# A change to a kernel

A Trainium2 kernel in raw Bass. Each change is traced through the code before it is run; then its result is given, and at the end why.

## The inputs

From the reference program:

~~~python
D_MODEL = 1024
BATCH = 1
SEQ = 4096
DEPTH = 1
HEAD_DIM = 64
ROT_DIM = HEAD_DIM // 4
ROPE_THETA = 500000.0
BLOCK = 128
N_MEM = 256
D_MIX = D_MODEL
C_HEADS = 4
C_W = C_HEADS * HEAD_DIM
A_Q_HEADS = (D_MIX - C_W) // (2 * HEAD_DIM)
A_KV_HEADS = 2
A_GROUP = A_Q_HEADS // A_KV_HEADS
A_W = A_Q_HEADS * HEAD_DIM
A_KV_W = A_KV_HEADS * HEAD_DIM
A_WINDOW = 128
B_HEADS = A_Q_HEADS
B_W = B_HEADS * HEAD_DIM
B_CONFIGS = ((128, 1), (512, 4), (2048, 16))
RMS_EPS = 1e-6
IN_WIDTHS = (A_W, A_KV_W, A_KV_W, A_W,
             B_W, B_W, B_W, B_W,
             C_W, C_W)
D_IN = sum(IN_WIDTHS)
IN_SPLITS = tuple(int(s) for s in np.cumsum(IN_WIDTHS)[:-1])
kernel_name = "hybrid_swa_sink_dilated_memxattn_layer"
_drawn_inputs = setup_inputs
def setup_inputs(seed: int = 0) -> dict:
    key = jax.random.key(seed)
    ks = jax.random.split(key, 10)
    f32 = jnp.float32
    x = jax.random.normal(ks[0], (BATCH, SEQ, D_MODEL), f32)
    mem = jax.random.normal(ks[1], (BATCH, N_MEM, D_MODEL), f32)
    pre_norm = 1.0 + 0.02 * jax.random.normal(ks[2], (DEPTH, D_MODEL), f32)
    w_in = jax.random.normal(ks[3], (DEPTH, D_MODEL, D_IN), f32) * D_MODEL ** -0.5
    sink_a = 0.5 * jax.random.normal(ks[4], (DEPTH, A_Q_HEADS), f32)
    mem_norm = 1.0 + 0.02 * jax.random.normal(ks[5], (DEPTH, D_MODEL), f32)
    w_mem_kv = jax.random.normal(ks[6], (DEPTH, D_MODEL, 2 * C_W), f32) * D_MODEL ** -0.5
    w_out = jax.random.normal(ks[7], (DEPTH, D_MIX, D_MODEL), f32) * D_MIX ** -0.5
    post_norm = 1.0 + 0.02 * jax.random.normal(ks[8], (DEPTH, D_MODEL), f32)
    return {"x": x, "mem": mem, "pre_norm": pre_norm, "w_in": w_in,
            "sink_a": sink_a, "mem_norm": mem_norm, "w_mem_kv": w_mem_kv,
            "w_out": w_out, "post_norm": post_norm}
def setup_inputs(seed=0):
    import zlib
    import numpy as np
    out = dict(_drawn_inputs(seed))
    spreads = {}
    factors = {'sink_a': 8.0, 'mem_norm': 5.989, 'post_norm': 4.222}
    for name, (base, spread) in spreads.items():
        noise = np.random.default_rng([zlib.crc32(name.encode()), seed]).standard_normal(out[name].shape)
        drawn = base * np.exp(spread * noise) if base else spread * noise
        out[name] = __import__('jax').numpy.asarray(drawn.astype(out[name].dtype))
    for name, factor in factors.items():
        out[name] = (out[name] * factor).astype(out[name].dtype)
    return out
~~~

## The kernel

This version passes the check below. Parts that the changes do not touch are left out, as marked.

~~~python
import itertools
from collections import namedtuple
from contextlib import ExitStack
import concourse.bass as bass
from concourse import mybir
F32 = mybir.dt.float32
F32R = mybir.dt.float32r
ALU = mybir.AluOpType
ACT = mybir.ActivationFunctionType
P = 128
D = 1024
KD = D // P
SEQ = 4096
NMEM = 256
HD = 64
CHUNK = 512
HALF = SEQ // 2
NCH = HALF // CHUNK
# ... lines 19 to 25 left out
MEM_TILES = (20, 21)
QK_ROWS = 1536
# ... lines 28 to 34 stand in the diff
    with ExitStack() as ctx:
        sb = lambda n, s, d=F32: ctx.enter_context(nc.sbuf_tensor("p_" + n, s, d))
        sem = lambda n: ctx.enter_context(nc.semaphore("p_" + n))
# ... lines 38 to 40 left out
        KH = KD // 2
        NJ = 7
        NP = len(PAIRS)
# ... lines 44 to 72 left out
        ps_t = ctx.enter_context(nc.psum_tensor("p_ps_t", [P, 2, CHUNK], F32))
# ... lines 74 to 79 left out
        mem = m_all[:, 0:2 * D].rearrange("p (t d) -> p t d", d=D)
# ... lines 81 to 105 left out
        def number(g, j):
            return NJ * g + (FIRST.index(j) if g == 0 else j)
# ... lines 108 to 188 left out
        def slots(body, first=0):
# ... lines 190 to 870 left out
    by = q[:, 0, :].rearrange("p (r a) -> p r a", a=P)
# ... lines 872 to 875 left out
def natural_queries(nc, q, place, copied):
    by = q[:, 0, :].rearrange("p (r a) -> p r a", a=P)
    nc.gpsimd.tensor_copy(q[:, place, :].rearrange("p (b r a) -> p b r a", r=16, a=8),
                          by.rearrange("p r (b a) -> p b r a", a=8)).then_inc(copied, 1)
def by_residue(k):
    return k.rearrange("p (r a) -> p r a", r=16)
def named(**things):
    return namedtuple("Named", list(things))(**things)
class Unit:
    def __init__(self, kind, q, k, keys, tiles, out, column):
        self.kind = kind
        self.q, self.k, self.keys = q, k, keys
        self.tiles, self.out, self.column = tiles, out, column
def units_of(kind, s):
    def far(r):
        return Unit("r16", r, r, 256 if s else 128, [("v16", 0, r), ("v16", 1, r)][0 if s else 0:2 if s else 1], r % 4, r)
# ... lines 892 to 898 stand in the diff
        n = 16 * s + b
        tiles = [("v1", m // 16, m % 16) for m in (n - 1, n) if m >= 0]
        return Unit("r1", b, n, P * len(tiles), tiles, b % 4, (32 if kind == "B" else 0) + b)
# ... lines 902 to 913 left out
    place, at = {"r16": lambda: (0, u.q), "r4": lambda: (1, 4 * u.q[1] + u.q[0]),
                 "r1": lambda: (2 if s is None else 1 + s, u.q), "mem": lambda: (s, u.q)}[u.kind]()
    return q[:, place, at * P:(at + 1) * P]
def keys_of(k, u):
    if u.kind == "mem":
        return k
    by = by_residue(k)
# ... lines 921 to 926 left out
def place_of(bank, u):
    if u.kind in ("r16", "mem"):
        return bank[:, u.out * P:(u.out + 1) * P]
    by = bank.rearrange("p (r a) -> p r a", a=32)
    if u.kind == "r4":
        return by[:, 4 * u.out:4 * u.out + 4, :].rearrange("p i (b a) -> p b i a", a=8)
# ... lines 933 to 940 stand in the diff
    PLANS = [units_of(kind, s) for s in range(2)]
    FLAT = [[u for g in plan for u in g] for plan in PLANS]
    NU = len(FLAT[0])
    NP = NU // 2
    NG = len(PLANS[0])
# ... lines 946 to 952 stand in the diff
    bank_of = []
    at = 0
# ... lines 955 to 960 left out
    def ge(eng, sem, value):
        if not isinstance(value, int) or value > 0:
            eng.wait_ge(sem, value)
    sem = lambda n: ctx.enter_context(nc.semaphore(kind + "_" + n))
    q, k_hi, k_lo, v, pT, ident = buf.q, buf.k_hi, buf.k_lo, buf.v, buf.pT, buf.ident
# ... lines 966 to 985 stand in the diff
    gate_loaded = [sem(f"y_free_gate_loaded{b}") for b in range(2)]
    y_stored = [sem("y_stored0"), buf.last_stored if kind == "C" else sem("y_stored1")]
    mask_loaded = sem("mask_loaded") if prev else None
    scores_ready, max_ready, sums_ready = sem("scores_ready"), sem("max_ready"), sem("sums_ready")
    weighted, turned, turned_copied = sem("weighted"), sem("turned"), sem("turned_copied")
# ... lines 991 to 1002 stand in the diff
    def number(phase):
        return phase[0] * 2 + phase[1]
    def copied_by(p):
        return COPIES * p + (1 if kind == "B" else 0)
    TOTAL = 2 * heads * NP
    def loads(sp):
# ... lines 1009 to 1038 left out
        def load_k(h, s, parts=("hi", "lo")):
# ... lines 1040 to 1080 left out
        def load_gate(h, s):
            if h > 0:
                sp.wait_ge(y_stored[s], 32 * h)
            elif prev:
                sp.wait_ge(prev.y_stored[s], 32 * prev.heads)
            for g in range(2):
                sp.dma_start(gate[g * HD:(g + 1) * HD, s, :], stored_half(sc["gate"], h, s, g)).then_inc(gate_loaded[s], 16)
        def load_mask():
            sp.wait_ge(prev.max_ready, prev.TOTAL - prev.NP + 8)
            sp.dma_start(buf.masks["B16"], io["maskA"]).then_inc(mask_loaded, 16)
        def store(h, s):
            sp.wait_ge(done_sem, (h * 2 + s) * NC + NC)
# ... lines 1093 to 1109 stand in the diff
    def natural_part(p, g):
        return (q[:, 1 + p % 2, g * CHUNK:(g + 1) * CHUNK].rearrange("p (b r a) -> p b r a", r=16, a=8),
                by_residue(q[:, 0, :])[:, :, 32 * g:32 * g + 32].rearrange("p r (b a) -> p b r a", a=8).bitcast(F32))
    def tensor_parts(pe):
        def scores(phase, slot):
            h, s = phase
            n = number(phase) * NP + slot
            if slot == 0:
                p = number(phase)
                if kind == "C":
                    pe.wait_ge(q_loaded[s], 32 * h + 32)
# ... lines 1121 to 1142 left out
            if prev and isinstance(h, int) and h + s == 0 and slot < NS:
                if slot < prev.NS:
                    pe.wait_ge(prev.max_ready, prev.TOTAL - prev.NS + 1 + slot)
                if slot == 3 and prev.kind == "B":
                    pe.wait_ge(prev.coef_ready, prev.phases)
# ... lines 1148 to 1151 left out
            for j in range(2):
                u = FLAT[s][2 * slot + j]
                out = ps_s[:, slot % NS, j, 2 * P - u.keys:]
                w = queries_of(q, u, {"B": None, "A": s, "C": number(phase) % 3}[kind])
# ... lines 1156 to 1178 stand in the diff
            if e == 0:
                if kind == "C":
                    pe.wait_ge(v_loaded[0], 16 * heads)
                elif kind == "A":
# ... lines 1183 to 1189 left out
            first = 2 * e in first_of
# ... lines 1191 to 1198 left out
            for at in range(2):
                for j in range(2):
# ... lines 1201 to 1205 left out
                    tile += 2 * h if kind == "C" else 0
                    last = nc.tensor.matmul(place_of(ps_o[j * HD:(j + 1) * HD, bank % 2, :], u),
# ... lines 1208 to 1211 left out
        def turn(phase, e):
# ... lines 1213 to 1215 left out
            if prev and isinstance(p, int) and p == 0 and e < 2:
                pe.wait_ge(prev.turned_copied, prev.TOTAL + e - 1)
            ge(pe, turned_copied, p * NP + e - 1)
            for j in range(2):
                u = FLAT[s][2 * e + j]
                for at in range(2 - len(u.tiles), 2):
# ... lines 1222 to 1228 stand in the diff
            dve.wait_ge(coef_ready, 1)
        C1 = 1 if kind == "A" else 0
        def scores(phase, slot):
# ... lines 1232 to 1234 left out
            dve.wait_ge(scores_ready, n + 1)
            if prev and isinstance(h, int) and h == 0:
                dve.wait_ge(prev.turned, prev.TOTAL - (1 - s) * prev.NP - NP + slot + 1)
# ... lines 1238 to 1241 left out
            for j in range(2):
                u = FLAT[s][2 * slot + j]
                a = 2 * P - u.keys
                start = sink[:, 1, h:h + 1] if kind == "A" else 3e38
# ... lines 1246 to 1252 stand in the diff
            if (slot, place) == (1, 0):
# ... lines 1254 to 1347 stand in the diff
        def finish_rest(phase, d):
            if kind == "B" and last_of.get(d, -1) >= MERGED:
                c = last_of[d] - MERGED
                add_far(c, 1).then_inc(bank_read, 1)
        def add_far(c, g):
            bank = ps_o[:, (MERGED + c) % 2, :].rearrange("p (u r a) -> p u r a", u=4, a=32)
            far = y16.rearrange("p (u r) a -> p u r a", u=2)
            whole = summed.rearrange("p u (r a) -> p u r a", a=32)
            rows = slice(g * HD, (g + 1) * HD)
            for of in range(2):
                last = nc.vector.tensor_tensor(
# ... lines 1359 to 1361 left out
        def finish_bank(phase, d, c):
# ... lines 1363 to 1368 left out
            if kind == "C":
                by = gate[:, s, c * CHUNK:(c + 1) * CHUNK]
            else:
                by = gate[:, s, :].rearrange("p (r a) -> p r a", a=HD)[:, :, 32 * c:32 * c + 32]
                bank = bank.rearrange("p (u r a) -> p u r a", u=4, a=32)
                by = by.rearrange("p (u r) a -> p u r a", u=4)
# ... lines 1375 to 1378 left out
            else:
                nc.vector.tensor_tensor(by, bank, by, ALU.mult).then_inc(bank_read, 1)
        def gated(phase, d):
            if kind != "B" or last_of.get(d, -1) < MERGED:
                return
            h, s = phase
            c = last_of[d] - MERGED
# ... lines 1386 to 1392 stand in the diff
            p = number(phase)
            act.wait_ge(max_ready, p * NP + slot + 1)
            for j in range(2):
# ... lines 1396 to 1412 stand in the diff
            p = number(phase)
            act.wait_ge(turned, p * NP + e + 1)
            if prev and isinstance(p, int) and p == 0 and e < 4:
                act.wait_ge(prev.values_done, prev.TOTAL + e - 3)
            ge(act, values_done, p * NP + e - 3)
            a = [2 * P - FLAT[s][2 * e + j].keys for j in range(2)]
            if a[0] == a[1]:
                nc.scalar.activation(pT[:, e % 4, :, a[0]:], ps_t[:, e % 2, :, a[0]:],
                                     ACT.Copy).then_inc(turned_copied, 1)
            else:
                nc.scalar.activation(pT[:, e % 4, 0, a[0]:], ps_t[:, e % 2, 0, a[0]:], ACT.Copy)
                nc.scalar.activation(pT[:, e % 4, 1, a[1]:], ps_t[:, e % 2, 1, a[1]:],
                                     ACT.Copy).then_inc(turned_copied, 1)
        def keep(phase, d):
            if not 0 <= last_of.get(d, -1) < MERGED:
                return
            p, g = number(phase), last_of[d]
            act.wait_ge(values_done, p * NP + d + 1)
# ... lines 1431 to 1458 stand in the diff
        sp.dma_start(ahead.yT[:, b, k:k + 4, :], sc["y"][k * P:(k + 4) * P, bass.ts(i, n)].rearrange(
            "(k p) n -> p k n", p=P)).then_inc(ahead.y_loaded[b], 16)
def attend_stage(nc, io, sc, early, probs, ahead):
    with ExitStack() as ctx:
        sb = lambda n, shape, d=F32: ctx.enter_context(nc.sbuf_tensor("a_" + n, shape, d))
        NU = B_UNITS
        sb("early_places", [P, 3 * HALF + 2 * SEQ + FIXED])
        buf = named(
            early=early, last_stored=ahead.last_stored,
            q=early.q,
            k_hi=early.k_hi, k_lo=early.k_lo,
            v={n: sb(n, [P, 2, 16, HD]) for n in ("v16", "v4", "v1")},
# ... lines 1471 to 1481 stand in the diff
        CONSTS = 16 * (3 + len(MASKS))
        groups = []
        for kind in "BAC":
            groups.append(head_group(nc, io, sc, kind, buf, ctx, groups[-1] if groups else None))
        def slots_of(a, c, b, d):
# ... lines 1487 to 1491 left out
            keep = c.g.TAIL if a else 0
# ... lines 1493 to 1505 left out
        def tensor_round(a, c, b, d):
            for i, slot in enumerate(slots_of(a, c, b, d)):
                for v in slot.new:
                    a.parts.scores(a.phase, v)
                if slot.pair:
# ... lines 1511 to 1517 stand in the diff
        def vector_round(a, c, b, d):
            for i, slot in enumerate(slots_of(a, c, b, d)):
                if c:
                    c.parts.exchange(c.phase, i, 0)
                if slot.ahead:
                    x, e = slot.ahead
                    x.parts.scale(x.phase, e)
                if c:
# ... lines 1526 to 1533 stand in the diff
                if slot.four_before:
                    x, e = slot.four_before
                    x.parts.finish_rest(x.phase, e)
                if slot.five_before:
                    x, e = slot.five_before
# ... lines 1539 to 1544 stand in the diff
                    c.parts.exchange(c.phase, i)
                if slot.pair:
                    x, e = slot.pair
                    x.parts.copy(x.phase, e)
                if slot.three_before:
                    x, e = slot.three_before
# ... lines 1551 to 1558 stand in the diff
                parts = parts_of(g)
                for h, s in itertools.product(range(g.heads), range(2)):
                    a = named(g=g, parts=parts, phase=(h, s))
                    round_(a, c, b, d)
                    c, b, d = a, c, b
            round_(None, c, b, d)
        with nc.Block() as block:
            @block.sync
            def _(sp):
                for b in range(4):
                    sp.wait_ge(early.a_stored[b], early.stored[b])
                B, A, C = (g.loads(sp) for g in groups)
# ... lines 1571 to 1664 left out
            def _(pool):
                B, A, C = groups
                half = KD // 2
                def load_sum(n):
                    pool.wait_ge(A.scores_ready, 6 * A.NP)
                    pool.dma_start(ahead.w_sums[n], sc["w_sums"][n * P:(n + 1) * P, :].rearrange(
                        "p (k n) -> p k n", n=CHUNK)).then_inc(ahead.w_sums_moved, 16)
                def load_w(n):
                    pool.wait_ge(B.done_sem, B.phases * NC)
# ... lines 1674 to 1679 stand in the diff
                for n in range(3):
                    pool.wait_ge(C.done_sem, (1 + n) * NC)
                    load_w(n)
                for g in (B, A):
                    for b in range(2):
                        pool.wait_ge(g.y_stored[b], 32 * g.heads)
                pool.wait_ge(C.y_stored[0], 32 * C.heads)
def finish_stage(nc, io, sc, out, ahead):
    with ExitStack() as ctx:
        sb = lambda n, s, d=F32: ctx.enter_context(nc.sbuf_tensor("f_" + n, s, d))
        sem = lambda n: ctx.enter_context(nc.semaphore("f_" + n))
        TW, KH = 256, KD // 2
# ... lines 1692 to 1760 left out
        with nc.Block() as block:
# ... lines 1762 to 1803 left out
                def copy(i, b):
                    act.wait_ge(multiplied, NM * i + 1)
                    if late(i):
                        act.wait_ge(lower_ready, i - 1)
                    nc.scalar.activation(v[:, b, :], ps[:, b, 0, :], ACT.Copy).then_inc(copied, 1)
# ... lines 1809 to 1923 left out
            def _(pe):
                def pair(i, b):
                    for n, j in enumerate(order(i)):
# ... lines 1927 to 1934 left out
                        for k in range(KH):
                            nc.tensor.matmul(bank, y_hi[:, j, k, :], w_hi_at(j, k), start=j < 4 and k == 0, stop=False, skip_group_check=True)
                            nc.tensor.matmul(bank, y_hi[:, j, k, :], w_lo_at(j, k), start=False, stop=False, skip_group_check=True)
                            last = nc.tensor.matmul(bank, y_lo[:, j, k, :], w_hi_at(j, k), start=False, stop=k == KH - 1,
                                                    skip_group_check=True)
                        last.then_inc(multiplied, 1)
# ... lines 1941 to 1945 left out
def build(nc, io, out):
    scratch = lambda n, s, d=F32: nc.dram_tensor("scratch_" + n, s, d, kind="Internal").ap()
    sc = {
        "qk_hi": scratch("qk_hi", [QK_ROWS, SEQ]), "qk_lo": scratch("qk_lo", [QK_ROWS, SEQ]), "w_s": scratch("w_s", [len(PAIRS), 4, P, CHUNK]),
# ... lines 1950 to 1955 stand in the diff
        with ExitStack() as places:
            places.enter_context(nc.sbuf_tensor("probs0", [P, 2 * SEQ], F32))
# ... lines 1958 to 1961 left out
            k_hi, k_lo = (places.enter_context(nc.sbuf_tensor(n, [P, SEQ], F32R)) for n in ("k_hi", "k_lo"))
            fixed = places.enter_context(nc.sbuf_tensor("fixed", [P, FIXED], F32))
            places.enter_context(nc.sbuf_tensor("far_and_middle_values", [P, SEQ], F32))
            w0_hi = places.enter_context(nc.sbuf_tensor("w0_hi", [P, KD // 2, CHUNK], F32R))
        with ExitStack() as places:
            places.enter_context(nc.sbuf_tensor("probs_and_q", [P, 3 * SEQ * 2 + 3 * HALF], F32))
            w_sums = [places.enter_context(nc.sbuf_tensor(f"w_sum{n}", [P, KD // 2, CHUNK], F32)) for n in range(1, 5)]
        at = list(itertools.accumulate([P] + [2 * P] * len(MASKS) + [SEL]))
        consts = named(ident=fixed[:, 0:P], masks={kind: fixed[:, at[i]:at[i + 1]] for i, kind in enumerate(MASKS)},
                       sel=fixed[:, at[3]:at[4]], sink=fixed[:, at[4]:at[4] + 12].rearrange("p (a n) -> p a n", a=2))
        early = named(later_keys=later_keys, consts=consts, consts_loaded=sem("consts_loaded"), q=q, k_hi=k_hi, k_lo=k_lo, q_loaded=sem("q_loaded"), q_copied=sem("q_copied"), k_loaded=[sem(f"k_loaded{s}") for s in range(2)],
                      a_stored=[sem(f"a_stored{b}") for b in range(4)], stored=[])
        sem = lambda n: ctx.enter_context(nc.semaphore("f_" + n))
        differences = named(w_loaded=sem("w_loaded"), w_made=sem("w_made"), w_sums_moved=sem("w_sums_moved"))
        project_stage(nc, io, sc, early, differences)
        probs = ctx.enter_context(nc.sbuf_tensor("probs", [P, 2, B_UNITS, 2 * P], F32))
# ... lines 1978 to 2001 left out
    half, row, a = np.arange(2)[:, None, None], np.arange(16)[None, :, None], np.arange(P)[None, None, :]
# ... lines 2003 to 2005 left out
def constants():
    import numpy as np
    rot = HD // 4
    inv = (np.float32(500000.0) ** (-np.arange(0, rot, 2, dtype=np.float32) / np.float32(rot))).astype(np.float32)
# ... lines 2010 to 2019 left out
    def mask(q, k, inclusive):
        q, k = q[:, None], k[None, :]
# ... lines 2022 to 2029 stand in the diff
            "sel": sel, "ident": np.eye(P, dtype=np.float32)}
def channels(kind, n):
    def group(part, heads):
        first = [h * HD if h < 8 else 1024 + (h - 8) * HD for h in heads]
# ... lines 2034 to 2040 left out
    if kind == "P":
        parts = ((1, 0), (2, 0), (3, 0), (1, 1), (2, 1), (3, 1))[2 * n:2 * n + 2]
        return [group(part, range(8 * i, 8 * i + 8)) for part, i in parts]
    return [tile({"C": MEM_TILES, "V": V_TILES, "G": GATE_TILES}[kind][2 * n + t]) for t in range(2)]
# ... lines 2045 to 2065 left out
~~~

## The check

Each version is built for the chip and then run in the instruction-level simulator with its race detector on. The run must end, and the outputs must be finite and agree with the reference within bounds. A version can fail by a data race, a semaphore race, a deadlock, NaN or inf, wrong values, a read of memory that it has not written, or a refusal by the build. The simulator fills memory that was never written with NaN and refuses most reads of bytes that still belong to an earlier tile.

## Change 1, to the kernel above

~~~diff
--- before.py
+++ after.py
@@ -28,7 +28,7 @@
 QA, KA, QB, KB, QC = 0, 384, 512, 896, 1280
 B_UNITS = 48
 MASKS = ("B16", "B4", "B1")
-SEL = 28 + NCH * P
+SEL = 24
 FIXED = 12 * P
 SWAP = [*range(8, 16), *range(8), *range(24, 32), *range(16, 24)]
 def project_stage(nc, io, sc, early, ahead):
@@ -892,7 +892,7 @@
     def middle(c, r):
         n = NCH * s + c
         tiles = [("v4", m // NCH, (m % NCH) * 4 + r) for m in (n - 1, n) if m >= 0]
-        return Unit("r4", (c, r), (n, r), P * len(tiles), tiles, r, 16 + 4 * c + r)
+        return Unit("r4", (c, r), (n, r), P * len(tiles), tiles, r, 16 + 4 * r + c)
     def near(b):
         if kind == "C":
             return Unit("mem", b, 0, 2 * P, [("v1", 0, 0), ("v1", 0, 1)], b % 4, b)
@@ -933,8 +933,6 @@
     return by[:, :, 8 * u.out:8 * u.out + 8]
 def head_group(nc, io, sc, kind, buf, ctx, prev):
     heads = {"A": 6, "B": 6, "C": 4}[kind]
-    Q_SLOTS = {1: 0, 3: 1, 5: 2, 7: 3}
-    N_SLOTS = {2: 0, 4: 1, 6: 2, 8: 3}
     Q_ORDER = {8: 1, 9: 2, 10: 3, 11: 4}
     q_row = {"A": QA, "B": QB, "C": QC}[kind]
     y_row = {"A": 0, "B": 384, "C": 768}[kind]
@@ -946,7 +944,7 @@
     EARLY = 13 if kind == "B" else 1
     COPIES = {"B": 4, "A": 4, "C": 0}[kind]
     NS = 3 if kind == "B" else 4
-    TAIL = 18 if kind == "B" else 4
+    TAIL = 14 if kind == "B" else 4
     kinds_v = {"A": ["v1"], "B": ["v16", "v4", "v1"], "C": ["v1"]}[kind]
     last_of = {}
     first_of = {}
@@ -966,20 +964,19 @@
     if kind == "C":
         k_hi, k_lo = (buf.v["v4"][:, i, :, :].rearrange("p t n -> p (t n)").bitcast(F32R) for i in range(2))
         v = {"v1": v["v16"]}
-    probs, stat, coef, work = (buf.probs[:, :, B_UNITS - NU:, :], buf.stat[:, :, :, 0:NU], buf.coef[:, :, 0:NU],
+    probs, stat, coef, work = (buf.probs[:, :, B_UNITS - NU:, :], buf.stat, buf.coef[:, :, 0:NU],
                                buf.work[:, :, 0:NU])
     sink, sel, moved = buf.sink, buf.sel, buf.moved
     masks = {"A": {"r1": buf.masks["B16"]}, "C": {"mem": buf.masks["B4"]},
              "B": {"r16": buf.masks["B16"], "r4": buf.masks["B4"], "r1": buf.masks["B1"]}}[kind]
-    gate, picked = buf.gate, buf.picked
+    gate, middles = buf.gate, buf.middles
     y16, summed = buf.probs[:, 0, 0:8, 0:P], buf.probs[:, 0, 8:12, 0:P]
-    sel16, col16, col4 = sel[:, 0:8], sel[:, 8:24], sel[:, 24:28]
-    group4 = sel[:, 28:].rearrange("p (b n) -> p b n", n=P)
+    sel16, col16 = sel[:, 0:8], sel[:, 8:24]
     ps_s, ps_t, ps_o, ps_x = buf.ps_s, buf.ps_t, buf.ps_o, buf.ps_s[:, 3, :, :].rearrange("p a n -> p (a n)")
     q_loaded = [sem(f"q_loaded{s}") for s in range(2)] if kind == "C" else sem("q_loaded")
     q_copied = buf.early.q_copied if kind == "B" else sem("q_copied") if kind == "A" else None
     natural_copied = sem("natural_copied") if kind == "B" else None
-    k_loaded = [[sem(f"k_loaded{i}{s}") for s in range(2)] for i in range(2)]
+    k_loaded = [[sem(f"k_loaded{i}{s}") for s in range({"A": 2, "B": 2 - 2 * i, "C": 1 - i}[kind])] for i in range(2)]
     later_keys = buf.early.later_keys
     v_loaded = [sem(f"v_loaded{s}") for s in range(2)]
     far_v_loaded = [sem(f"far_v_loaded{s}") for s in range(2)] if kind == "B" else None
@@ -991,12 +988,21 @@
     values_done = sem("values_done")
     bank_read = sem("bank_read")
     coef_ready = sem("coef_ready")
-    step, exps_ready = sem("step"), sem("exps_ready")
+    step, exps_ready = (sem("step"), sem("exps_ready")) if kind != "C" else (None, None)
     if kind == "B":
         kept, y_ready, shifted = sem("kept"), sem("y_ready"), sem("shifted")
         spread, gathered, spread_back, gathered_back = sem("spread"), sem("gathered"), sem("spread_back"), sem("gathered_back")
+        weights_ready, middle_stored, middle_loaded, middle_back = (sem(n) for n in (
+            "weights_ready", "middle_stored", "middle_loaded", "middle_back"))
     done_sem = y_ready if kind == "B" else bank_read
-    DVE_STEPS = 8 if kind == "B" else 1
+    DVE_STEPS = 5
+    def stat_of(s, x, u):
+        n = {"r16": lambda: 16 * x + u.q, "r4": lambda: 32 + 8 * u.q[1] + 4 * x + u.q[0],
+             "r1": lambda: (64 if kind == "B" else 0) + 16 * x + u.q, "mem": lambda: 16 * x + u.q}[u.kind]()
+        return stat[:, s, n:n + 1]
+    def near_stat(s, x):
+        first = (64 if kind == "B" else 0) + 16 * x
+        return stat[:, s, first:first + 16]
     def stored_half(of, h, s, g):
         at = s * HALF + g * HALF // 2
         return of[bass.ds(y_row + h * HD, HD), at:at + HALF // 2]
@@ -1093,17 +1099,6 @@
             for g in range(2):
                 sp.dma_start(stored_half(sc["y"], h, s, g), gate[g * HD:(g + 1) * HD, s, :]).then_inc(y_stored[s], 16)
         return named(store=store, q=load_q, k=load_k, v=load_v, gate=load_gate, mask=load_mask, memory=load_memory)
-    def copy_natural(eng, phase, slot, copy):
-        n = number(phase)
-        for p, first in ((0, 1), (1, 10)) if n == 0 else ((n + 1, 2),):
-            if first <= slot < first + 2 and p < 2 * heads:
-                if slot == first:
-                    eng.wait_ge(q_loaded, 32 * p + 32)
-                    if p < 2:
-                        eng.wait_ge(prev.scores_ready, prev.TOTAL)
-                    else:
-                        eng.wait_ge(scores_ready, (p - 1) * NP)
-                copy(p, slot - first)
     def natural_piece(g):
         return (q[:, 2, g * CHUNK:(g + 1) * CHUNK].rearrange("p (b r a) -> p b r a", r=16, a=8),
                 by_residue(q[:, 0, :])[:, :, 32 * g:32 * g + 32].rearrange("p r (b a) -> p b r a", a=8))
@@ -1156,23 +1151,16 @@
                 nc.tensor.matmul(out, w, keys_of(keys_hi, u), start=True, stop=False)
                 last = nc.tensor.matmul(out, w, keys_of(keys_lo, u), start=False, stop=True)
             last.then_inc(scores_ready, 1)
-        def exchange(phase, slot):
-            p, s = number(phase), phase[1]
-            if kind == "B" and slot == 4:
-                pe.wait_ge(spread, p + 1)
+        def gather(phase, slot):
+            if kind == "B" and slot == 11:
+                pe.wait_ge(spread, number(phase) + 1)
                 for x in range(2):
-                    nc.tensor.matmul(ps_x[:, 16 * x:16 * x + 16], moved[:, x, :], col16, start=True, stop=True)
-                for b in range(NCH):
-                    last = nc.tensor.matmul(ps_x[:, 128 + 32 * b:160 + 32 * b].rearrange("p (x n) -> p x n", x=2), group4[:, b, :],
-                                            stat[:, s, :, 16:32], start=True, stop=True)
+                    last = nc.tensor.matmul(ps_x[:, 16 * x:16 * x + 16], moved[:, x, :], col16, start=True, stop=True)
                 last.then_inc(gathered, 1)
-            if kind == "B" and slot == 13:
-                pe.wait_ge(spread_back, p + 1)
-                nc.tensor.matmul(ps_x[:, 64:80], moved[:, 2, :], col16, start=True, stop=True)
-                for r in range(NCH):
-                    last = nc.tensor.matmul(ps_x[:, 256 + 16 * r:272 + 16 * r], group4[:, r, :], work[:, 7, 16:32],
-                                            start=True, stop=True)
-                last.then_inc(gathered_back, 1)
+        def give_back(phase, slot):
+            if kind == "B" and slot == 7:
+                pe.wait_ge(spread_back, number(phase) + 1)
+                nc.tensor.matmul(ps_x[:, 64:80], moved[:, 2, :], col16, start=True, stop=True).then_inc(gathered_back, 1)
         def times_values(phase, e):
             h, s = phase
             p = number(phase)
@@ -1222,7 +1210,7 @@
                     last = nc.tensor.transpose(ps_t[:, e % 2, j, at * P:(at + 1) * P],
                                                probs[:, s, 2 * e + j, at * P:(at + 1) * P], ident[:])
             last.then_inc(turned, 1)
-        return named(scores=scores, exchange=exchange, turn=turn, times_values=times_values)
+        return named(scores=scores, gather=gather, give_back=give_back, turn=turn, times_values=times_values)
     def vector_parts(dve):
         if kind == "A":
             nc.vector.tensor_scalar(sink[:, 1, :], sink[:, 0, :], -1.0, None, ALU.mult).then_inc(coef_ready, 1)
@@ -1246,7 +1234,7 @@
                 last = nc.vector.tensor_tensor_reduce(
                     out=probs[:, s, 2 * slot + j, a:], in0=ps_s[:, slot % NS, j, a:], in1=masks[u.kind][:, a:],
                     scale=-SCALE, scalar=start, op0=ALU.add, op1=ALU.min,
-                    accum_out=stat[:, s, 0, u.column:u.column + 1])
+                    accum_out=stat_of(s, 0, u))
             last.then_inc(max_ready, 1)
         def inverse(phase, slot, place):
             p, s = number(phase), phase[1]
@@ -1254,94 +1242,77 @@
                 dve.wait_ge(sums_ready, p * NP + NP)
                 if kind == "A":
                     dve.wait_ge(exps_ready, p + 1)
-                    nc.vector.tensor_tensor(work[:, 1, :], work[:, 0, :], stat[:, s, 1, :], ALU.add).then_inc(step, 1)
+                    nc.vector.tensor_tensor(work[:, 1, :], work[:, 0, :], near_stat(s, 1), ALU.add).then_inc(step, 1)
                     dve.wait_ge(step, p + 1)
-                nc.vector.reciprocal(coef[:, s, :], work[:, 1, :] if kind == "A" else stat[:, s, 1, :]).then_inc(coef_ready, 1)
+                nc.vector.reciprocal(coef[:, s, :], work[:, 1, :] if kind == "A" else near_stat(s, 1)).then_inc(coef_ready, 1)
         def exchange(phase, slot, place):
             p, s = number(phase), phase[1]
             at = (slot, place)
             done = p * DVE_STEPS
-            m1 = stat[:, s, 0, 32:48]
-            x = ps_x[:, 0:64].rearrange("p (a x n) -> p a x n", a=2, x=2)
+            far = ps_x[:, 0:32].rearrange("p (x b) -> p x b", x=2)
+            middle = middles.rearrange("p (b x c) -> p x c b", x=2, c=NCH)
+            by_chunk = lambda of: of.rearrange("p (c b) -> p c b", b=NCH)
             low, ex, inv = work[:, 1, 0:16], work[:, 3, :], work[:, 6, 0:16]
             if at == (1, 2):
+                dve.wait_ge(max_ready, p * NP + NP)
+                dve.wait_ge(gathered, p + 1)
+                nc.vector.tensor_tensor(work[:, 0, 0:16], far[:, 0, :], near_stat(s, 0), ALU.min).then_inc(step, 1)
+            if at == (2, 0):
+                dve.wait_ge(step, done + 1)
+                dve.wait_ge(middle_loaded, 64 * p + 64)
+                nc.vector.tensor_tensor(by_chunk(low), middle[:, 0, :, :], by_chunk(work[:, 0, 0:16]), ALU.min).then_inc(step, 1)
+            if at == (2, 1):
+                dve.wait_ge(step, done + 2)
+                nc.vector.tensor_tensor(work[:, 2, 0:16], low, far[:, 0, :], ALU.subtract)
+                nc.vector.tensor_tensor(by_chunk(work[:, 2, 16:32]), by_chunk(low), middle[:, 0, :, :], ALU.subtract)
+                nc.vector.tensor_tensor(work[:, 2, 32:48], low, near_stat(s, 0), ALU.subtract).then_inc(shifted, 1)
+            if at == (4, 0):
+                dve.wait_ge(exps_ready, p + 1)
                 dve.wait_ge(sums_ready, p * NP + NP)
-                nc.vector.tensor_tensor(moved[:, 0:2, :].rearrange("p x (r a) -> p x r a", a=8),
-                                        stat[:, s, :, 0:16].unsqueeze(3).broadcast_to([P, 2, 16, 8]),
-                                        sel16.unsqueeze(1).unsqueeze(1).broadcast_to([P, 2, 16, 8]), ALU.mult).then_inc(spread, 1)
-            if at == (5, 2):
-                dve.wait_ge(gathered, p + 1)
-                nc.vector.tensor_tensor(picked[:, 0:128].rearrange("p (n r) -> p n r", r=NCH),
-                                        ps_x[:, 128:256].rearrange("p (n r) -> p n r", r=NCH),
-                                        col4.unsqueeze(1).broadcast_to([P, 32, NCH]), ALU.mult).then_inc(step, 1)
-                nc.vector.tensor_tensor(work[:, 0, 0:16], x[:, 0, 0, :], m1, ALU.min).then_inc(step, 1)
-            if at == (6, 0):
-                dve.wait_ge(step, done + 1)
-                nc.vector.reduce_sum(ps_x[:, 32:64].rearrange("p (n b) -> p b n", b=NCH),
-                                     picked[:, 0:128].rearrange("p (b n r) -> p b n r", b=NCH, r=NCH),
-                                     mybir.AxisListType.X).then_inc(step, 1)
-            if at == (6, 1):
+                nc.vector.tensor_tensor(work[:, 4, 0:16], ex[:, 0:16], far[:, 1, :], ALU.mult)
+                nc.vector.tensor_tensor(by_chunk(work[:, 4, 16:32]), by_chunk(ex[:, 16:32]), middle[:, 1, :, :], ALU.mult)
+                nc.vector.tensor_tensor(work[:, 4, 32:48], ex[:, 32:48], near_stat(s, 1), ALU.mult).then_inc(step, 1)
+            if at == (4, 1):
                 dve.wait_ge(step, done + 3)
-                nc.vector.tensor_tensor(low, x[:, 1, 0, :], work[:, 0, 0:16], ALU.min).then_inc(step, 1)
-            if at == (6, 2):
-                dve.wait_ge(step, done + 4)
-                nc.vector.tensor_tensor(work[:, 2, 0:32].rearrange("p (a n) -> p a n", a=2),
-                                        low.unsqueeze(1).broadcast_to([P, 2, 16]), x[:, :, 0, :], ALU.subtract)
-                nc.vector.tensor_tensor(work[:, 2, 32:48], low, m1, ALU.subtract).then_inc(shifted, 1)
-            if at == (9, 0):
-                dve.wait_ge(exps_ready, p + 1)
-                nc.vector.tensor_tensor(work[:, 4, 0:32].rearrange("p (a n) -> p a n", a=2),
-                                        ex[:, 0:32].rearrange("p (a n) -> p a n", a=2), x[:, :, 1, :], ALU.mult)
-                nc.vector.tensor_tensor(work[:, 4, 32:48], ex[:, 32:48], stat[:, s, 1, 32:48], ALU.mult).then_inc(step, 1)
-            if at == (9, 1):
-                dve.wait_ge(step, done + 5)
                 nc.vector.reduce_sum(work[:, 5, 0:16], work[:, 4, :].rearrange("p (a n) -> p n a", a=3),
                                      mybir.AxisListType.X).then_inc(step, 1)
-            if at == (9, 2):
-                dve.wait_ge(step, done + 6)
+            if at == (4, 2):
+                dve.wait_ge(step, done + 4)
                 nc.vector.reciprocal(inv, work[:, 5, 0:16]).then_inc(step, 1)
-            if at == (10, 0):
-                dve.wait_ge(step, done + 7)
+            if at == (5, 0):
+                dve.wait_ge(step, done + 5)
+                nc.vector.tensor_tensor(work[:, 7, 0:16], ex[:, 0:16], inv, ALU.mult)
+                nc.vector.tensor_tensor(work[:, 7, 16:32].rearrange("p (b c) -> p c b", c=NCH), by_chunk(ex[:, 16:32]),
+                                        by_chunk(inv), ALU.mult).then_inc(weights_ready, 1)
                 nc.vector.tensor_tensor(coef[:, s, 32:48], ex[:, 32:48], inv, ALU.mult)
-                nc.vector.tensor_tensor(work[:, 7, 0:32].rearrange("p (a n) -> p a n", a=2),
-                                        ex[:, 0:32].rearrange("p (a n) -> p a n", a=2),
-                                        inv.unsqueeze(1).broadcast_to([P, 2, 16]), ALU.mult).then_inc(shifted, 1)
-            if at == (10, 1):
-                dve.wait_ge(shifted, 2 * p + 2)
+            if at == (5, 1):
+                dve.wait_ge(weights_ready, p + 1)
                 nc.vector.tensor_tensor(moved[:, 2, :].rearrange("p (n a) -> p n a", a=8),
                                         work[:, 7, 0:16].unsqueeze(2).broadcast_to([P, 16, 8]),
                                         sel16.unsqueeze(1).broadcast_to([P, 16, 8]), ALU.mult).then_inc(spread_back, 1)
-            if at == (14, 0):
+            if at == (9, 0):
                 dve.wait_ge(gathered_back, p + 1)
-                nc.vector.tensor_tensor(picked[:, 0:64].rearrange("p (n b) -> p n b", b=NCH),
-                                        ps_x[:, 256:320].rearrange("p (n b) -> p n b", b=NCH),
-                                        col4.unsqueeze(1).broadcast_to([P, 16, NCH]), ALU.mult).then_inc(step, 1)
-                nc.vector.tensor_copy(coef[:, s, 0:16], ps_x[:, 64:80])
-            if at == (14, 1):
-                dve.wait_ge(step, done + 8)
-                nc.vector.reduce_sum(coef[:, s, 16:32].rearrange("p (c r) -> p r c", r=NCH),
-                                     picked[:, 0:64].rearrange("p (r c b) -> p r c b", r=NCH, b=NCH),
-                                     mybir.AxisListType.X).then_inc(coef_ready, 1)
+                nc.vector.tensor_copy(coef[:, s, 0:16], ps_x[:, 64:80]).then_inc(coef_ready, 1)
+        def spread_far(phase, slot):
+            if kind != "B" or slot != 9:
+                return
+            p, s = number(phase), phase[1]
+            dve.wait_ge(sums_ready, p * NP + 8)
+            nc.vector.tensor_tensor(moved[:, 0:2, :].rearrange("p x (r a) -> p x r a", a=8),
+                                    stat[:, s, 0:32].rearrange("p (x r) -> p x r", x=2).unsqueeze(3).broadcast_to([P, 2, 16, 8]),
+                                    sel16.unsqueeze(1).unsqueeze(1).broadcast_to([P, 2, 16, 8]), ALU.mult).then_inc(spread, 1)
         def scale(phase, e):
             h, s = phase
             p = number(phase)
             if e == 0:
                 dve.wait_ge(coef_ready, p + 1 + C1)
+            if kind == "B" and e == 8:
+                dve.wait_ge(middle_back, 64 * p + 64)
             for j in range(2):
                 u = FLAT[s][2 * e + j]
                 place = probs[:, s, 2 * e + j, 2 * P - u.keys:]
                 last = nc.vector.tensor_scalar(place, place, coef[:, s, u.column:u.column + 1], None, ALU.mult)
             last.then_inc(weighted, 1)
-        def copy_queries(phase, slot):
-            p = number(phase)
-            if kind == "B" and slot in N_SLOTS and p > 0:
-                if N_SLOTS[slot] == 0:
-                    dve.wait_ge(q_loaded, 32 * p)
-                    dve.wait_ge(scores_ready, p * NP)
-                nc.vector.tensor_copy(*natural_piece(N_SLOTS[slot])).then_inc(natural_copied, 1)
-            if kind == "A":
-                copy_natural(dve, phase, slot, lambda p, g: nc.vector.tensor_copy(
-                    *natural_part(p, 2 + g)).then_inc(q_copied, 1))
         def finish(phase, d):
             if last_of.get(d, -1) >= MERGED:
                 finish_bank(phase, d, last_of[d] - MERGED)
@@ -1386,7 +1357,7 @@
             dve.wait_ge(bank_read, number(phase) * NC + c + 1)
             by = gate[:, s, :].rearrange("p (u r a) -> p u r a", u=4, a=HD)[:, :, :, 32 * c:32 * c + 32]
             nc.vector.tensor_tensor(by, summed.rearrange("p u (r a) -> p u r a", a=32), by, ALU.mult).then_inc(y_ready, 1)
-        return named(scores=scores, exchange=exchange if kind == "B" else inverse, scale=scale, finish=finish, finish_rest=finish_rest, gated=gated, copy_queries=copy_queries)
+        return named(scores=scores, exchange=exchange if kind == "B" else inverse, spread_far=spread_far, scale=scale, finish=finish, finish_rest=finish_rest, gated=gated)
     def scalar_parts(act):
         def scores(phase, slot):
             h, s = phase
@@ -1396,17 +1367,17 @@
                 u = FLAT[s][2 * slot + j]
                 place = probs[:, s, 2 * slot + j, 2 * P - u.keys:]
                 last = nc.scalar.activation(place, place, ACT.Exp, scale=-1.0,
-                                            bias=stat[:, s, 0, u.column:u.column + 1],
-                                            accum_out=stat[:, s, 1, u.column:u.column + 1])
+                                            bias=stat_of(s, 0, u),
+                                            accum_out=stat_of(s, 1, u))
             last.then_inc(sums_ready, 1)
         def exchange(phase, slot):
             p, s = number(phase), phase[1]
             if kind == "A" and slot == 0:
                 act.wait_ge(max_ready, p * NP + NP)
-                nc.scalar.activation(work[:, 0, :], stat[:, s, 0, :], ACT.Exp,
+                nc.scalar.activation(work[:, 0, :], near_stat(s, 0), ACT.Exp,
                                      bias=sink[:, 0, phase[0]:phase[0] + 1]).then_inc(exps_ready, 1)
-            if kind == "B" and slot == 7:
-                act.wait_ge(shifted, 2 * p + 1)
+            if kind == "B" and slot == 3:
+                act.wait_ge(shifted, p + 1)
                 nc.scalar.activation(work[:, 3, :], work[:, 2, :], ACT.Exp).then_inc(exps_ready, 1)
         def copy(phase, e):
             h, s = phase
@@ -1431,28 +1402,50 @@
             ge(act, bank_read, p * NC)
             nc.scalar.activation(y16[:, 4 * g:4 * g + 4, :], ps_o[:, g % 2, :].rearrange("p (u n) -> p u n", n=P),
                                  ACT.Copy).then_inc(kept, 1)
-        def copy_queries(phase, slot):
-            if kind == "A":
-                copy_natural(act, phase, slot, lambda p, g: nc.scalar.activation(
-                    *natural_part(p, g), ACT.Copy).then_inc(q_copied, 1))
+        return named(scores=scores, exchange=exchange, copy=copy, keep=keep)
+    def pool_parts(pool):
+        def gather(phase):
+            p, s = number(phase), phase[1]
+            pool.wait_ge(sums_ready, p * NP + 20)
+            pool.dma_start(sc["middle_stats"], stat[:, s, 32:64]).then_inc(middle_stored, 16)
+            pool.wait_ge(middle_stored, 32 * p + 16)
+            for b in range(NCH):
+                pool.dma_start(middles[:, 8 * b:8 * b + 8],
+                               sc["middle_stats"][32 * b:32 * b + 32, :].rearrange("j (r e) -> r j e", r=NCH)).then_inc(middle_loaded, 16)
+        def give_back(phase):
+            p, s = number(phase), phase[1]
+            pool.wait_ge(weights_ready, p + 1)
+            pool.dma_start(sc["middle_weights"], work[:, 7, 16:32]).then_inc(middle_stored, 16)
+            pool.wait_ge(middle_stored, 32 * p + 32)
+            for r in range(NCH):
+                pool.dma_start(coef[:, s, 16 + 4 * r:20 + 4 * r],
+                               sc["middle_weights"][32 * r:32 * r + 32, :].rearrange("j (b c) -> b j c", c=NCH)).then_inc(middle_back, 16)
+        def cast(phase):
             p = number(phase)
-            if kind != "B" or slot not in Q_SLOTS or isinstance(p, int) and p == 0:
-                return
-            i = Q_SLOTS[slot]
-            if i == 0:
-                act.wait_ge(scores_ready, p * NP)
-                act.wait_ge(q_loaded, 32 * p)
-            by = by_residue(q[:, 0, :])
-            to = q[:, 1, i * CHUNK:(i + 1) * CHUNK].rearrange("p (b i a) -> p b i a", i=4, a=8)
-            of = by[:, 4 * i:4 * i + 4, :].rearrange("p i (b a) -> p b i a", a=8)
-            nc.scalar.activation(to, of.bitcast(F32), ACT.Copy).then_inc(q_copied, 1)
-        return named(scores=scores, exchange=exchange, copy=copy, keep=keep, copy_queries=copy_queries)
+            if kind == "B" and p > 0:
+                pool.wait_ge(q_loaded, 32 * p)
+                pool.wait_ge(scores_ready, p * NP)
+                for i in range(4):
+                    nc.gpsimd.tensor_copy(q[:, 1, i * CHUNK:(i + 1) * CHUNK].rearrange("p (b i a) -> p b i a", i=4, a=8),
+                                          by_residue(q[:, 0, :])[:, 4 * i:4 * i + 4, :].rearrange(
+                                              "p i (b a) -> p b i a", a=8).bitcast(F32)).then_inc(q_copied, 1)
+                for g in range(4):
+                    nc.gpsimd.tensor_copy(*natural_piece(g)).then_inc(natural_copied, 1)
+            if kind == "A" and p < 2 * heads:
+                pool.wait_ge(q_loaded, 32 * p + 32)
+                if p < 2:
+                    pool.wait_ge(prev.scores_ready, prev.TOTAL)
+                else:
+                    pool.wait_ge(scores_ready, (p - 1) * NP)
+                for g in range(4):
+                    nc.gpsimd.tensor_copy(*natural_part(p, g)).then_inc(q_copied, 1)
+        return named(gather=gather, give_back=give_back, cast=cast)
     return named(
         kind=kind, heads=heads, phases=2 * heads, NP=NP, NS=NS, TAIL=TAIL, EARLY=EARLY, TOTAL=TOTAL,
         scores_ready=scores_ready, values_done=values_done, max_ready=max_ready, turned=turned,
         turned_copied=turned_copied, bank_read=bank_read, coef_ready=coef_ready, done_sem=done_sem, y_stored=y_stored,
         q_copied=q_copied, copied_by=copied_by, natural_copied=natural_copied,
-        loads=loads, tensor_parts=tensor_parts, vector_parts=vector_parts, scalar_parts=scalar_parts)
+        loads=loads, tensor_parts=tensor_parts, vector_parts=vector_parts, scalar_parts=scalar_parts, pool_parts=pool_parts)
 def load_y(sp, sc, ahead, i, b, rows=(0, KD // 2)):
     n = ahead.yT.shape[3]
     for k in rows:
@@ -1471,11 +1464,11 @@
             gate=sb("gate", [P, 2, HALF // 2]),
             probs=probs,
             pT=sb("pT", [P, 4, 2, 2 * P]),
-            stat=sb("stat", [P, 2, 2, NU]),
+            stat=sb("stat", [P, 2, 2 * NU]),
             coef=sb("coef", [P, 2, NU]),
             masks=early.consts.masks, ident=early.consts.ident, sink=early.consts.sink, sel=early.consts.sel,
             work=sb("work", [P, 8, NU]),
-            moved=sb("moved", [P, 3, P]), picked=sb("picked", [P, P]),
+            moved=sb("moved", [P, 3, P]), middles=sb("middles", [P, 32]),
             ps_s=ctx.enter_context(nc.psum_tensor("a_ps_s", [P, 4, 2, 2 * P], F32)),
             ps_t=ctx.enter_context(nc.psum_tensor("a_ps_t", [P, 2, 2, 2 * P], F32)),
             ps_o=ctx.enter_context(nc.psum_tensor("a_ps_o", [P, 2, CHUNK], F32)))
@@ -1511,7 +1504,9 @@
                     x, e = slot.pair
                     x.parts.turn(x.phase, e)
                 if c:
-                    c.parts.exchange(c.phase, i)
+                    c.parts.give_back(c.phase, i)
+                for v in slot.new:
+                    a.parts.gather(a.phase, v)
                 if slot.two_before and slot.two_before[1] % 2:
                     for x, e in (slot.three_before, slot.two_before):
                         x.parts.times_values(x.phase, e)
@@ -1526,8 +1521,6 @@
                     c.parts.exchange(c.phase, i, 1)
                 for v in slot.new:
                     a.parts.scores(a.phase, v)
-                if a:
-                    a.parts.copy_queries(a.phase, i)
                 if slot.three_before:
                     x, e = slot.three_before
                     x.parts.finish(x.phase, e)
@@ -1539,6 +1532,8 @@
                     x.parts.gated(x.phase, e)
                 if c:
                     c.parts.exchange(c.phase, i, 2)
+                for v in slot.new:
+                    a.parts.spread_far(a.phase, v)
         def scalar_round(a, c, b, d):
             for i, slot in enumerate(slots_of(a, c, b, d)):
                 if c:
@@ -1551,8 +1546,18 @@
                     x.parts.keep(x.phase, e)
                 for v in slot.new:
                     a.parts.scores(a.phase, v)
-                if a:
-                    a.parts.copy_queries(a.phase, i)
+        def pool_round(a, c, b, d):
+            if a and a.g.kind == "B":
+                a.parts.cast(a.phase)
+                if c:
+                    c.parts.give_back(c.phase)
+                a.parts.gather(a.phase)
+            elif a and a.g.kind == "A":
+                n = 2 * a.phase[0] + a.phase[1]
+                if n == 0:
+                    a.parts.cast((0, 0))
+                    c.parts.give_back(c.phase)
+                a.parts.cast(((n + 1) // 2, (n + 1) % 2))
         def rounds(eng, round_, parts_of):
             c = b = d = None
             for g in groups:
@@ -1674,6 +1679,7 @@
                     rows, at = ((0, 0), (half, 0), (half, CHUNK))[n]
                     pool.dma_start((ahead.b11, ahead.b21, ahead.b22)[n], io["w_out"][rows * P:(rows + half) * P, at:at + CHUNK].rearrange(
                         "(k p) n -> p k n", p=P)).then_inc(ahead.w_loaded, 16)
+                rounds(pool, pool_round, lambda g: g.pool_parts(pool))
                 for n in range(4):
                     pool.wait_ge(A.done_sem, (9 + n) * NC)
                     load_sum(n)
@@ -1950,6 +1956,7 @@
         **{n: scratch(n, [SEQ, len(V_TILES) * P]) for n in ("v16", "v4", "v1")}, "gate": scratch("gate", [D, SEQ]), "y": scratch("y", [D, SEQ]),
         "mk_hi": scratch("mk_hi", [256, NMEM]), "mk_lo": scratch("mk_lo", [256, NMEM]),
         "mv": scratch("mv", [NMEM, 256]), "w_sums": scratch("w_sums", [4 * P, KD // 2 * CHUNK]),
+        "middle_stats": scratch("middle_stats", [P, 32]), "middle_weights": scratch("middle_weights", [P, 16]),
     }
     with ExitStack() as ctx:
         sem = lambda n: ctx.enter_context(nc.semaphore("e_" + n))
@@ -2022,8 +2029,7 @@
         return np.concatenate([np.where(k >= q if inclusive else k > q, 0.0, NEG), np.where(k <= q, 0.0, NEG)], 1).astype(np.float32)
     j = p[:, None]
     n = lambda m: np.arange(m)[None, :]
-    sel = np.concatenate([j % 8 == n(8), j // 8 == n(16), j // 32 == n(4)]
-                         + [j == 32 * b + n(P) % 32 for b in range(NCH)], 1).astype(np.float32)
+    sel = np.concatenate([j % 8 == n(8), j // 8 == n(16)], 1).astype(np.float32)
     order = token_order()
     return {"cos": cos[:, order], "sin": sin[:, order], "maskB16": mask(at16, at16, True), "maskB4": mask(at4q, at4k, True),
             "maskB1": mask(at1, at1, True), "maskA": mask(at1, at1, False), "maskC": np.zeros((P, 2 * P), np.float32),
~~~

### Trace

1. Hunks in order.
 - `SEL` goes from 540 to 24.
 - The middle column becomes `16 + 4 * r + c`.
 - `Q_SLOTS` and `N_SLOTS` go, and `TAIL` goes from 18 to 14 for B.
 - `stat` is flattened to [P, 2, 96], `picked` becomes `middles` [P, 32], and the `group4` and `col4` selectors go.
 - `k_loaded` lists shrink, C loses `step` and `exps_ready`, and four semaphores are new.
 - `DVE_STEPS` is 5, and `stat_of` and `near_stat` are new.
 - `copy_natural` and `copy_queries` leave ScalarE and VectorE.
 - TensorE gets `gather` (new slot 11) and `give_back` (slot 7).
 - The VectorE exchange is rewritten and `spread_far` is added.
 - GpSimd gets `gather`, `give_back`, `cast` and `pool_round`, with two DRAM scratch tensors.
 - `constants` builds a 24-column `sel`.

2. Constants. `sel` is now 8 + 16 = 24 columns, equal to `SEL`. The used part of `fixed` is 128 + 768 + 24 + 12 = 932 of 1536 floats. `sel[:, 8:24]` is `col16`. Sizes agree.

3. Layout of `stat`. Far is at `16 * x + r` (0..31), middle at `32 + 8 * r + 4 * x + c` (32..63), near at `64 + 16 * x + b` (64..95). Nothing overlaps within 96. For A and C only 0..31 is used. A phase 0 writes half s=0 while B's last phase uses s=1. A phase 1 comes a round later, after the B exchange has read its stats.

4. Does the middle permutation land on the right rows? In the query cast, `(b i a)` with i=4, a=8 puts middle partition at 32b + 8i + a. The natural order `(b r a)` with r=16 puts the same token at 8(4r+i) + a = 32r + j, where j = 8i + a. So the need is `middles[32r+j, 8b+4x+c] = stat[32b+j, 32+8r+4x+c]`. The load for b takes rows 32b..32b+31 as `"j (r e) -> r j e"`, giving row 32r + j and e = 4x + c. The view `"p (b x c) -> p x c b"` reads the same index. Correct.

5. Return path. Weights are stored at `work[:, 7, 16 + 4b + c]` through `"p (b c) -> p c b"`, while `by_chunk(ex)` reads 4c + b. The load for r sends rows 32r+j as `"j (b c) -> b j c"` to partition 32b + j, columns 16+4r+c. `scale` reads column 16 + 4r + c. The changed column is what makes this match.

6. Will the DMA take a [128, 8] side against a [4, 32, 8] side? The element counts are equal (1024), as are 128×4 and 4×32×4, and the last dim is contiguous. The SBUF side steps partitions in dim 0 only, as the Trainium skill's DMA rules require. Whether the builder insists on equal ranks is not shown, so this stays a risk.

7. Step counting. `step` goes up at (1,2), (2,0), (4,0), (4,1), (4,2): five, equal to `DVE_STEPS`. Waits are done+1, +2, +3, +4, +5 in that order. `shifted` and `weights_ready` rise once a phase, and `spread_back` and `gathered_back` match `p + 1`. `coef_ready` rises once a phase at (9,0), so A's `prev.coef_ready, prev.phases` still means 12.

8. DMA semaphores. GpSimd runs gather 0, give_back 0, gather 1, so `middle_stored` goes 16, 32, 48, and each value is waited for before the next store. The waits `32 * p + 16` and `32 * p + 32` agree. The four loads give 64 a phase on `middle_loaded` and on `middle_back`, and only full totals are awaited. Phase p+1's increments start after VectorE has passed the wait for phase p: through `sums_ready` for the gather, through `weights_ready` for the return.

9. Reuse of bytes.
 - `middles` is rewritten after `sums_ready >= (p+1)*24 + 20`. That follows VectorE's slot-19 scores, placed after the read of `middles` at (4,0) if new slots advance about one a step.
 - `work[:, 7, 16:32]` is rewritten at (5,0) of the next phase, after `middle_back` was awaited at e == 8.
 - `stat[:, s, 32:64]` is rewritten two phases later, after `middle_loaded`.
 - `moved[:, 0:2]` is rewritten after `gathered` was awaited at (1,2).

10. PSUM bank 3. B has `NS = 3`, so `ps_x` is apart from B scores. `give_back` writes after `spread_back`, which VectorE raises after its last far read. Could `gather` for the next phase collide with the copy of `ps_x[:, 64:80]` at (9,0)? `gather` waits for `spread`, raised by `spread_far` at new slot 9, which is emitted at the end of its step. With new slot 9 at step 9 or later it follows (9,0). The generator of `slot.new` is left out; 24 new slots beside 14 + 10 pairs fit one a step.

11. Transition B to A. A's slot 3 scores wait on TensorE for B's last `coef_ready`, which now needs `give_back` at step 7 instead of the old step 13. The old order had to put A's slot 3 no earlier than that step, so the move earlier loosens the cycle, unless the unseen slot layout moves with `TAIL`.

12. GpSimd order. In B it casts p (needs `q_loaded` 32p and scores of p-1), returns p-1, gathers p. The old casts ran from step 1, before the old exchange finished at 14, so the query loads already could not depend on that exchange. In A, n = 0 casts phases 0 and 1 with the last B return between; n = 10 casts 11; n = 11 asks for 12 and is skipped by `p < 2 * heads`. Each A phase gets four `q_copied`, and each B phase after phase 0 gets four `q_copied` and four `natural_copied`, as before.

13. Cast hazards. B overwrites `q[:, 1]` and `q[:, 2]` after all scores of p-1. A waits for `(p - 1) * NP`, so phase p-2 has left its place. All operands are SBUF, legal for GpSimd, and `natural_queries` already copies this tensor there.

14. Remaining reads. `near_stat` maxima are covered by `max_ready`, and the sums at (4,0) by `sums_ready`. `coef[:, s, 32:48]` has no increment of its own, but a later VectorE operation raises `coef_ready`, and that queue is strict FIFO. `scale` at e == 8 is the first middle pair if far fills slots 0 to 7, as `sums_ready` + 8 in `spread_far` supposes. Each far and middle operation has one PSUM input at most. `work[:, 2]` and `work[:, 3]` alternate through `shifted` and `exps_ready`.

15. Shortened lists. B loses the second pair of `k_loaded` and C loses three of four. Their uses are left out, so an index past the end cannot be excluded. Semaphores fall on balance.

16. Forecast. No fault follows from the printed lines. The riskiest access is the DRAM round trip of the middle statistics, closed by `dve.wait_ge(middle_loaded, 64 * p + 64)` and `dve.wait_ge(middle_back, 64 * p + 64)`. Left over are the DMA ranks and the unseen slot layout. A pass is the likely result.

Verdict before the run: it passes the check (chance of passing: 70 in 100).

### Result

The version passed the check. It also gave the right result on a Trainium2 chip.

## Why change 1 passed

A near version failed with a data race:

~~~text
RaceCondition: Single-core race (core 0)
READ(a_stat) without proper synchronization with prior op WRITE(a_stat) which is DVE instruction #875, but this READ is only synchronized with DVE instructions through #874.
Prior Instruction I-19266 : DVE TENSOR_TENSOR_REDUCE_ADD_MIN out=[dt.float32@probs_set+11776:[[24576, 128], [1, 256]], dt.float32@a_stat_set+71:[[192, 128], [1, 1]]] in=[dt.float32@a_ps_s_set+1024:[[2048, 128], [1, 256]], dt.float32@fixed_set+640:[[1536, 128], [1, 256]], 300000000000000000000000000000000000000, -0.125] isa_opcode=174 verify=True op_name=TENSOR_TENSOR_REDUCE_ADD_MIN rd1_en=True subdim=0 shape=CustomDveShape.TTSS imm2=0.0 row=1 perf_max=0 stateful=False 
[cut]
~~~

From that version to this one:

~~~diff
--- before.py
+++ after.py
@@ -1255,4 +1255,5 @@
             low, ex, inv = work[:, 1, 0:16], work[:, 3, :], work[:, 6, 0:16]
             if at == (1, 2):
+                dve.wait_ge(max_ready, p * NP + NP)
                 dve.wait_ge(gathered, p + 1)
                 nc.vector.tensor_tensor(work[:, 0, 0:16], far[:, 0, :], near_stat(s, 0), ALU.min).then_inc(step, 1)
~~~

The change takes the old wait at `(1, 2)`, `dve.wait_ge(sums_ready, p * NP + NP)`, to `(4, 0)`, and brings the read of the near maxima up from `(5, 2)` to `(1, 2)`. The first operation at `(1, 2)` reads `near_stat(s, 0)`, sixteen maxima that VectorE itself wrote through `accum_out=stat_of(s, 0, u)`. `gathered` does not cover them all: it follows `spread`, which `spread_far` raises at new slot 9, while the last near maxima are written at slot 23.

The line that keeps it right is `dve.wait_ge(max_ready, p * NP + NP)`. `max_ready` rises on the last reduction of each slot, so this value means that all 24 slots of the phase have finished.

The near version differs only by lacking that line. Its message names a read of `a_stat` against VectorE instruction #875, which writes column 71 = 64 + 7, a near maximum inside columns 64 to 79. Its `probs_set+11776` is 46 × 256, so it is unit 46, the first of slot 23, the last slot. Without the line the read was synchronized only through #874.

The message states the rule for the checker. The Trainium skill's VectorE page says that the DRAIN does not make a same-engine read-after-write safe. The near version on a chip: not run.

The trace in hindsight. The forecast was right. Step 14 holds the deciding point: "`near_stat` maxima are covered by `max_ready`". It is true, but it neither quotes the wait at `(1, 2)` nor says that `sums_ready` had guarded this read before and moved to `(4, 0)`. Step 16 called the DRAM round trip the riskiest access, while the near run broke at the same-engine read.

The result settles the doubt of step 6, since the DMAs of unequal rank were accepted and moved the right data, and that of step 15, since no index past the shortened `k_loaded` lists was met. Steps 9, 10 and 11 leaned on the left-out slot layout; the simulator run found no race or deadlock there.

To carry over. When a change moves a wait to a later point, list the reads that now come before it, and check that each value the same VectorE wrote still has a semaphore wait or an explicit drain covering its last writer.
